# A change to a kernel

A Trainium2 kernel in Tile. Each change is traced through the code before it is run; then its result is given, and at the end why.

## The inputs

From the reference program:

~~~python
D_MODEL = 1024
BATCH = 1
SEQ = 2048
DEPTH = 1
CHUNK = 64
D_S5 = D_MODEL // 2
D_RWKV = D_MODEL - D_S5
S5_GROUP = 16
S5_GROUPS = D_S5 // S5_GROUP
S5_STATE = 64
RWKV_HEAD = 64
RWKV_HEADS = D_RWKV // RWKV_HEAD
W_RANK = 64
A_RANK = 64
G_RANK = 128
N_RW_COLS = 3 * D_RWKV + W_RANK + A_RANK + G_RANK
N_PROJ = D_S5 + N_RW_COLS
D_FF = 4 * D_MODEL
RMS_EPS = 1e-6
GN_EPS = 64e-5
DT_MIN = 1e-3
DT_MAX = 1e-1
kernel_name = "hymba_s5_rwkv7_sandwich_block"
_first_inputs = setup_inputs
_narrow_inputs = setup_inputs
~~~

The reference program's inputs, by name, type and shape:

~~~text
x: float32 [1, 2048, 1024]
g_pre_mix: float32 [1, 1024]
w_in: float32 [1, 1024, 2304]
s5_lam_re: float32 [1, 32, 64]
s5_lam_im: float32 [1, 32, 64]
s5_log_dt: float32 [1, 32]
s5_b_re: float32 [1, 32, 64, 16]
s5_b_im: float32 [1, 32, 64, 16]
s5_c_re: float32 [1, 32, 16, 64]
s5_c_im: float32 [1, 32, 16, 64]
s5_d: float32 [1, 512]
s5_w_glu: float32 [1, 512, 512]
s5_b_glu: float32 [1, 512]
rw_mu: float32 [1, 1792]
rw_w0: float32 [1, 512]
rw_w_up: float32 [1, 64, 512]
rw_a0: float32 [1, 512]
rw_a_up: float32 [1, 64, 512]
rw_g_up: float32 [1, 128, 512]
rw_k_k: float32 [1, 512]
rw_k_a: float32 [1, 512]
rw_r_k: float32 [1, 8, 64]
rw_gn_w: float32 [1, 512]
rw_gn_b: float32 [1, 512]
w_out: float32 [1, 1024, 1024]
g_post_mix: float32 [1, 1024]
g_pre_mlp: float32 [1, 1024]
w_ff_up: float32 [1, 1024, 4096]
w_ff_down: float32 [1, 4096, 1024]
g_post_mlp: float32 [1, 1024]
~~~

## The kernel

This version passes the check below. Parts that the changes do not touch are left out, as marked.

~~~python
import collections
import heapq
import math
from contextlib import ExitStack
import numpy as np
import concourse.bass as bass
import concourse.tile as tile
from concourse import mybir
F32 = mybir.dt.float32
F32R = mybir.dt.float32r
I32 = mybir.dt.int32
AF = mybir.ActivationFunctionType
ALU = mybir.AluOpType
AX = mybir.AxisListType
PSUM = bass.MemoryType.PSUM
DRAM = bass.MemoryType.DRAM
SEQ, DM, DFF = 2048, 1024, 4096
BLK = 512
# ... lines 19 to 30 left out
NPAR = _o
# ... lines 32 to 44 left out
def constants():
    c = np.zeros((128, NCON), np.float32)
    p = np.arange(128)
    def put(n, v):
        o, w = CO[n]
        c[:, o:o + w] = v
# ... lines 51 to 65 left out
    put("kc", kc)
# ... lines 67 to 71 left out
class Engine:
    def __init__(self, chip, name, eng):
        self.chip, self.name, self.eng = chip, name, eng
    def __getattr__(self, op):
        def f(*args, **kw):
            outs, ins = [], []
            for i, v in enumerate(args):
                if isinstance(v, bass.AP):
                    (ins if i else outs).append(v)
            for k, v in kw.items():
                if isinstance(v, bass.AP):
                    (outs if k in ("out", "accum_out") else ins).append(v)
            if self.chip.peek is not None:
                self.chip.peek.append((self.name, outs, ins))
                return
            getattr(self.eng, op)(*args, **kw)
            self.chip.count(self.name, op, outs, ins, kw)
        return f
class Chip:
    def __init__(self, nc):
        self.nc, self.peek = nc, None
        self.free, self.ready, self.used = collections.defaultdict(float), {}, {}
        for n in ("tensor", "vector", "scalar", "gpsimd", "sync"):
# ... lines 95 to 101 stand in the diff
        if e == "tensor":
# ... lines 103 to 109 stand in the diff
            two = psum or op not in ("tensor_scalar", "tensor_copy", "memset")
            return 66 + (1.04 if two else 0.53) * n
        if e == "scalar":
            return (50 if psum else 93) + 0.835 * n + 90 * isinstance(kw.get("bias", kw.get("scale")), bass.AP)
        if e == "gpsimd":
            return 150.0 * n if kw.get("op") == ALU.pow else 70 + 2.26 * n
        return 470
# ... lines 117 to 119 left out
    def needy(self, margin):
        t = self.free["tensor"]
        k = int(t / self.TICK)
        need = (self.WARM - self.cols[k]) * (0.42 if self.cols[k - 1] >= self.WARM else 0.84)
        left = (k + 1) * self.TICK - t
        return 0 < need and left - margin < need <= left
    def pe(self, t, d, op, outs, ins, kw):
        x = ins[0] if op == "transpose" else kw["rhs"]
        n = x.shape[0] / 128 * (x.free_size() if x.dtype == F32R else (2 if op == "transpose" else 4) * outs[0].free_size())
# ... lines 129 to 143 left out
    def count(self, e, op, outs, ins, kw):
        t = self.free[e]
        for x in ins + outs:
            if x.name in self.ready:
                r, w = self.ready[x.name]
                if e != "sync" or w != "sync" or x in ins:
                    r += self.delay(e, w)
                    t = max(t, r)
        for x in outs:
            old = self.old.pop(x.name, None)
            for r, w in (self.used.get(x.name, (0, e)), self.used.get(old, (0, e)), self.ready.get(old, (0, e))):
# ... lines 155 to 160 stand in the diff
            n = outs[0].nbytes
            self.dma = max(self.dma, t + 1150) + (n() if callable(n) else n) / 357
            end = self.dma + 780
        for x in ins:
            if x.name not in self.used or self.used[x.name][0] < end:
                self.used[x.name] = (end, e)
        for x in outs:
            self.ready[x.name] = (max(end, self.ready.get(x.name, (0,))[0]), e)
        if e != "sync":
            self.last = max(self.last, end)
D, NL, SR, TR, GR = 4, 2, 6, 14, 3
B1, B2 = 388.68856151740107, 3001.992325578925
ORDER, ORDER0 = 'ugkrv', 'krugv'
# ... lines 174 to 183 stand in the diff
        kw = {} if space is None else {"space": space}
        return (ctx or self.ctx).enter_context(self.tc.tile_pool(name=name, bufs=bufs, **kw))
    def tt(self, *shape, ring="t", spare=0):
        pool, bufs, width, live = self.rings[ring]
        while True:
            busy = set()
            for e in self.eq:
# ... lines 191 to 194 left out
            if len(live) < bufs - spare:
                break
# ... lines 197 to 207 left out
    def take(self, *shape):
# ... lines 209 to 212 left out
        raise RuntimeError("no room")
    def close(self, *xs):
        for x in xs:
            self.closed.add(x.name)
    def t(self, pool, shape, tag, dt=F32, bufs=None):
        kw = {} if bufs is None else {"bufs": bufs}
        x = pool.tile(list(shape), dt, tag=tag, name=tag, **kw)
        self.reuse(x, pool, tag, bufs or pool.bufs)
        return x
    def reuse(self, x, pool, tag, n):
# ... lines 223 to 225 left out
        q.append(x.name)
    def setup(self):
        nc, a = self.nc, self.a
        self.cp = self.pool("const")
        self.wp = self.pool("w", 3)
        self.ap = self.pool("act", 8)
        self.dr = self.pool("dram", space=DRAM)
# ... lines 233 to 237 left out
        par = self.t(self.cp, [128, NPAR], "par")
        self.par = lambda n, j=0: par[:, PCOL[n] + j:PCOL[n] + j + 1]
        self.parw = lambda n, w: par[:, PCOL[n]:PCOL[n] + w]
        self.loads = [(con, a["con"]), (par, a["par"])]
        self.rstd2 = self.t(self.cp, [128, 16], "rstd2")
        self.hT = self.t(self.dr, [DM, SEQ], "hT")
        self.yT = self.t(self.dr, [512, SEQ], "yT")
        self.uT = self.t(self.dr, [512, 8, SEQ // 8], "uT")
# ... lines 246 to 252 stand in the diff
        self.s5c = self.t(self.dr, [16, 128, 2, 256], "s5c")
        self.s5k = self.t(self.cp, [128, 7, 32], "s5k")
        self.s5d = self.t(self.cp, [16, 32], "s5d")
    def derived(self):
# ... lines 257 to 260 left out
        for n, src, w, m, b in (("omu", "mu", 14, -1.0, 1.0), ("w0h", "w0", 4, 0.5, 0.0), ("a0h", "a0", 4, 0.5, 0.0),
                                ("kah", "ka", 4, 0.5, 0.0), ("ka1", "ka", 4, -0.5, 1.0), ("bgh", "bglu", 4, 0.5, 0.0)):
            self.der[n] = d[:, o:o + w]
            steps.append((self.der[n], self.parw(src, w), m, b))
            o += w
        raws = []
        for n in ("wa_up", "g_up"):
            raw = self.t(self.ep, [128, BLK], "xc_", bufs=2).rearrange("p (a b) -> p a b", b=128)
            nc.sync.dma_start(out=raw, in_=a[n].rearrange("p (a b) -> p a b", b=128))
            raws.append(raw)
# ... lines 271 to 274 left out
        yield self.par("mu")
# ... lines 276 to 278 left out
        yield raws[0]
        for x, o in ((wh, 0), (ah, 64)):
            y, lo = raws[0][o:o + 64], wal[o:o + 64]
            nc.scalar.copy(x[0:64], y)
            nc.scalar.copy(x[64:128], y)
            nc.vector.tensor_tensor(out=lo, in0=y, in1=x[o:o + 64].bitcast(F32), op=ALU.subtract)
            yield
        yield raws[1]
# ... lines 287 to 293 stand in the diff
        ops, nc.peek = nc.peek, None
# ... lines 295 to 301 stand in the diff
                yield flag
    def fire(self, *flags):
        for flag in flags:
            self.done[flag] = self.nc.last
    def bank(self, tag, shape=(128, BLK), flag=None):
        ring, pool, n = self.banks[tag]
        while len(ring) == n and not self.done.get(ring[0], 1e12) <= self.now:
# ... lines 309 to 311 left out
        ring.append(flag)
        return self.t(pool, shape, tag)
    def elem(self):
# ... lines 315 to 321 stand in the diff
                t = nc.free[e]
                for x in own:
                    if x in nc.ready:
# ... lines 325 to 330 stand in the diff
            pi |= ins
            po |= outs
        return best
    def merge(self, streams):
        nc = self.nc
        t0 = max(nc.free.values()) if self.kept else 0.0
        h = self.kept + [[g, t0, i, None] for i, g in enumerate(streams)]
        while any(x not in self.kept for x in h) or self.eq:
            r = [x for x in h if x[3] is None]
            b = BURST if nc.needy(MARGIN) else 0.0
            x = min(r, key=lambda x: (x[1] - (b if x[0].__name__ in DENSE else 0.0)
                                      + OFFSETS.get(x[0].__name__, 0.0), x[2])) if r else None
            e = self.elem()
# ... lines 344 to 349 stand in the diff
                    self.fire(flag)
            elif x is None:
                raise RuntimeError([(y[0].__name__, y[3]) for y in h])
            else:
                g = x[0]
                nc.last = self.now = x[1]
# ... lines 356 to 362 left out
                if v is None:
                    x[1] = nc.last + (0 if g.__name__ in ("preps", "toks", "gramss") else SLACK)
                elif isinstance(v, float):
                    x[1] = nc.last + v
                elif v == "poll":
                    x[1] += 50
                    if x[1] > max(nc.free.values()) + 1e5:
                        raise RuntimeError([(y[0].__name__, y[3]) for y in h])
                elif v == "vector":
                    x[1] = max(x[1], nc.free[v])
                elif isinstance(v, bass.AP):
                    x[1] = max(x[1], nc.ready[v.name][0])
                elif v in self.done:
                    x[1] = max(nc.last, self.done[v] + SLACK)
                else:
                    x[3] = v
                    x[1] = nc.last
# ... lines 380 to 383 left out
    def split(self, hi, lo, src, scale=None, eng=None):
        nc = self.nc
        if scale is None:
            nc.scalar.activation(out=hi, in_=src, func=AF.Copy)
            (eng or nc.vector).tensor_tensor(out=lo, in0=src, in1=hi.bitcast(F32), op=ALU.subtract)
        else:
            nc.scalar.activation(out=hi, in_=src, func=AF.Copy, scale=scale)
# ... lines 391 to 416 stand in the diff
        nc = self.nc
        for i in range(nw):
            yield from self.need(("ws", self.wi))
            whi, wlo = self.whl.pop(self.wi)
            for k in range(4):
                if first is not None:
                    yield from self.need(first + (4 * i + k,))
                x = act[4 * i + k]
                f, l = i == 0 and k == 0, i == nw - 1 and k == 3
                nc.tensor.matmul(ps, lhsT=whi[:, k], rhs=x[0], start=f, stop=False)
                yield
                nc.tensor.matmul(ps, lhsT=whi[:, k], rhs=x[1], start=False, stop=False)
                yield
                nc.tensor.matmul(ps, lhsT=wlo[:, k], rhs=x[0], start=False, stop=l)
                if flag:
                    self.fire(flag + (4 * i + k,))
                if k == 3:
                    self.fire(("wu", self.wi))
                    self.wi += 1
# ... lines 436 to 442 left out
    def bcast(self, r4, flag, o=None):
        nc = self.nc
        ps = yield from self.bank("gr", flag=flag)
        for tt in range(4):
            dg = self.t(self.sm, [128, 128], "diag", bufs=2 if self.dyn else 1)
# ... lines 448 to 456 left out
    def phase1(self, blocks=NB):
        nc, a = self.nc, self.a
        cx = ExitStack()
        with cx:
# ... lines 461 to 464 left out
            self.pmm = self.pool("pmm", 2, PSUM, cx)
            self.pgr = self.pool("pgr", GR, PSUM, cx)
            self.ppo = self.pool("ppo", 1, PSUM, cx)
            self.pcu = self.pool("pcu", 2, PSUM, cx)
# ... lines 469 to 471 left out
            self.look, self.dyn = 12, False
# ... lines 473 to 478 left out
            h = self.t(p1, [128, 768], "sub")
            self.g16 = h.rearrange("p (n t) -> p n t", t=48)
            self.sub = [h[0:64, 256 * i:256 * i + 256].rearrange("p (a b) -> p a b", b=16) for i in range(3)]
            self.yc = self.t(p1, [128, 16, 32], "yc")
            self.st = [self.t(p1, [128, 2, 64], f"st{j}") for j in range(2)]
            order = []
            for b in range(blocks):
                order += [16, 17]
                for j in range(4):
                    order += [{"k": 8, "r": 4, "u": 0, "v": 12}[o] + j for o in (ORDER if b or j else ORDER0) if o in "kruv"]
            self.rb = {}
            self.lanes = [(self.t(p1, [128, 4, 256], f"lm{i}"), self.t(p1, [128, 2, 256], f"lt{i}")) for i in range(NL)]
            self.xs = [self.take(128, BLK) for _ in range(8)]
            for k, x in enumerate(self.xs):
                nc.sync.dma_start(out=x, in_=a["xT"][k * 128:(k + 1) * 128, 0:BLK])
            for x, src in self.loads:
                nc.sync.dma_start(out=x, in_=src)
# ... lines 496 to 504 stand in the diff
                self.wl += (glu + out[0::2] if b + 1 < NB else out)
# ... lines 506 to 512 stand in the diff
                        self.s5_tables(), self.s5_lane(0), self.s5_lane(1), self.s5_lane(2), self.s5_lane(3), self.rwouts(), self.zfirst()])
    def chains(self):
        for u in self.units:
# ... lines 516 to 525 left out
    def inputs(self):
        yield from self.first()
# ... lines 528 to 531 left out
    def first(self):
# ... lines 533 to 556 left out
        act = self.nact = []
        for k in range(8):
            x = xs[k]
# ... lines 560 to 566 stand in the diff
            yield "vector"
    def toks(self):
        for u in self.units:
# ... lines 570 to 600 left out
    def act_split(self, b):
# ... lines 602 to 605 left out
        def load(k):
            xs[k] = self.t(self.ep, [128, BLK], "xc_", bufs=2)
            nc.sync.dma_start(out=xs[k], in_=a["xT"][k * 128:(k + 1) * 128, t0:t0 + BLK])
        load(0)
        load(1)
        for k in range(8):
            yield from self.need(("act", b - 1, k))
            xc = xs.pop(k)
            yield xc
            nc.vector.scalar_tensor_tensor(out=xc, in0=xc, scalar=self.par("gpm", k), in1=self.rb[b],
# ... lines 616 to 622 stand in the diff
            self.fire(("in", b, k))
            yield "vector"
    def proj(self, flag, last=None, first=None):
        ps = yield from self.bank("mm", flag=flag)
        yield from self.product(ps, self.act, 2, last, first)
        return ps
    def shifted(self, ps, m, flag=None):
# ... lines 630 to 632 left out
        t1 = yield from self.tt(128, BLK)
        mu = self.par("mu", i)
        def f1():
            nc.scalar.activation(out=t1, in_=ps, func=AF.Copy, scale=self.der["omu"][:, i:i + 1])
        def f2():
            nc.vector.scalar_tensor_tensor(out=o[:, 1:], in0=ps[:, :BLK - 1], scalar=mu, in1=t1[:, 1:],
                                           op0=ALU.mult, op1=ALU.add)
            nc.vector.scalar_tensor_tensor(out=o[:, 0:1], in0=self.carry[:, i:i + 1], scalar=mu, in1=t1[:, 0:1],
                                           op0=ALU.mult, op1=ALU.add)
            nc.vector.tensor_copy(self.carry[:, i:i + 1], ps[:, BLK - 1:BLK])
        self.later(f1)
        self.later(f2, flag)
        self.close(t1)
        return o
    def rank_up(self, n, x, j, ps):
        mm, (whi, wlo) = self.nc.tensor.matmul, self.lora[n]
        if n == "g":
            for i, (w, y) in enumerate(((whi, x[0]), (wlo, x[0]), (whi, x[1]))):
                mm(ps, lhsT=w[:, j], rhs=y, start=i == 0, stop=i == 2)
        else:
            mm(ps, lhsT=whi[:, j], rhs=x, start=True, stop=False)
            mm(ps, lhsT=wlo[:, j], rhs=x[0:64] if n == "w" else x[64:128], start=False, stop=True)
    def block(self):
        nc, L = self.nc, self.later
        yield from self.need(("in", self.ub, 0))
        self.act = self.nact
        ps = yield from self.proj(("xwa", self.ub), first=("in", self.ub))
        xwa = yield from self.shifted(ps, 16, ("xwa", self.ub))
        self.wa = (self.t(self.ep, [128, BLK], "wahi", F32R), self.t(self.ep, [128, BLK], "walo", F32R))
        L(lambda: nc.scalar.activation(out=xwa[0:64], in_=xwa[0:64], func=AF.Tanh))
        for x, y, h, l in zip(self.wa, (xwa[0:64], xwa[64:128]), (0, 64), (64, 0)):
# ... lines 664 to 670 stand in the diff
        self.xg = (self.t(self.ep, [128, BLK], "ghi", F32R), self.t(self.ep, [128, BLK], "glo", F32R))
        L(lambda: nc.scalar.activation(out=xg, in_=xg, func=AF.Tanh, scale=0.5))
        L(lambda: nc.vector.tensor_scalar(out=xg, in0=xg, scalar1=0.5, scalar2=0.5, op0=ALU.mult, op1=ALU.add))
        L(lambda: self.split(*self.xg, xg), ("xg", self.ub))
        self.close(xg)
    def tok_be(self, u):
# ... lines 677 to 681 left out
        for q in range(2):
            bet.append(self.t(self.up, [128, 4, 128], "bet", bufs=D))
# ... lines 684 to 690 left out
    def prep(self, u):
        nc, L = self.nc, self.later
        ep, up = self.ep, self.up
        b, j, s = u["b"], u["j"], u["s"]
        self.ub = b
        ch = lambda x: x.rearrange("p (c t) -> p c t", c=8)
        fl = lambda x: x.rearrange("p c t -> p (c t)")
# ... lines 698 to 704 stand in the diff
        psw = yield from gr("th")
        self.rank_up("w", self.wa[0], j, psw)
# ... lines 707 to 711 left out
        self.rank_up("a", self.wa[1], j, psa)
# ... lines 713 to 823 left out
    def grams(self, u):
        nc, L, up = self.nc, self.later, self.up
# ... lines 826 to 833 left out
        wr, lb, at = u["wr"], u["lb"], u["at"] = [], [], []
# ... lines 835 to 913 left out
    def inverse(self, u):
        nc, ep, s = self.nc, self.ep, u["s"]
        yield from self.need(("yd", s))
        at, yd, yc, g16, half = u["at"], u["yd"], self.yc, self.g16, self.half[u["j"] % 2]
# ... lines 918 to 928 left out
        def transpose(n):
            xc = self.t(ep, [128, 16, 32], "xc")
# ... lines 931 to 935 left out
        xc = transpose(128)
# ... lines 937 to 958 left out
        xc = transpose(96)
# ... lines 960 to 1072 left out
    def s5_params(self):
# ... lines 1074 to 1079 left out
        R = [m.rearrange("p a b -> p (a b)")[:, 512 * i:512 * i + 512] for m, _ in self.lanes for i in range(2)]
# ... lines 1081 to 1090 left out
        def par(*gs):
            gs = list(gs)
            while gs:
                for g in list(gs):
                    try:
                        next(g)
                    except StopIteration:
                        gs.remove(g)
                yield
# ... lines 1100 to 1213 left out
        put = lambda e, t: nc.sync.dma_start(out=pd[:, e], in_=t)
# ... lines 1215 to 1224 left out
        def factors():
# ... lines 1226 to 1249 left out
            x1, x2, t1, t2 = R[4:8]
# ... lines 1251 to 1502 left out
    def rwouts(self):
        nc = self.nc
        yield from self.need(*(("act", self.blocks - 1, k) for k in range(8)))
        A = [(self.t(self.ap, [128, BLK], "ahi", F32R), self.t(self.ap, [128, BLK], "alo", F32R)) for _ in range(4)]
        L = self.later
        for b in range(NB - 1):
            yield from self.need(*(("yT", 4 * b + j) for j in range(4)))
            for k in range(4):
# ... lines 1511 to 1513 left out
                L(lambda y=y, hi=hi: nc.scalar.activation(out=hi, in_=y, func=AF.Copy))
                L(lambda y=y, hi=hi, lo=lo: nc.vector.tensor_tensor(out=lo, in0=y, in1=hi.bitcast(F32), op=ALU.subtract),
                  ("rwi", b, k))
                self.close(y)
            for m in range(8):
                ps = yield from self.bank("mm", flag=("rwo", b, m))
                yield from self.product(ps, A, 1, first=("rwi", b))
# ... lines 1521 to 1524 left out
    def phase2(self):
        nc = self.nc
        cx = ExitStack()
        with cx:
            self.sm = self.pool("small2", 2, ctx=cx)
            self.look, self.dyn = 40, True
            self.rings = {"t": (self.pool("tmp2", 73, ctx=cx), 73, 512, set())}
            pmm = self.pool("pmm2", 6, PSUM, cx)
            pgr = self.pool("pgr2", 2, PSUM, cx)
# ... lines 1534 to 1540 stand in the diff
            self.fraw, self.fop = {}, {}
            self.plan()
            self.merge([self.dense(), self.posts(), self.hns(), self.finals(), self.rwin(), self.s5in(),
                        self.f_loads(), self.f_combine(), self.x_loads(), self.x_splits()])
    def hl(self):
        x = yield from self.tt(128, BLK)
        y = yield from self.tt(128, BLK)
        return x, y
    def zfirst(self):
        self.zact, self.z2 = ([[] for _ in range(NB)] for _ in range(2))
# ... lines 1551 to 1555 left out
    def s5in(self):
        for b in range(1, NB):
            if b >= 2:
                yield from self.need(("go", b - 2))
            for k in range(4):
                hi, lo = yield from self.hl()
                yield from self.zin(b, k, hi.bitcast(F32R), lo.bitcast(F32R))
    def zin(self, b, k, hi, lo):
        nc, L = self.nc, self.later
# ... lines 1565 to 1583 left out
        nc, L = self.nc, self.later
# ... lines 1585 to 1603 left out
        for hf in range(2):
            for fg in range(16):
                yield from self.ffup(hf, fg)
        for hf in range(2):
# ... lines 1608 to 1612 left out
    def glu(self, b):
        nc, L = self.nc, self.later
# ... lines 1615 to 1646 left out
        nc, L = self.nc, self.later
# ... lines 1648 to 1684 left out
    def posts(self):
        nc, L = self.nc, self.later
        for b in range(NB):
# ... lines 1688 to 1690 left out
            for m in range(8):
                x = yield from self.tt(128, BLK)
                nc.sync.dma_start(out=x, in_=self.a["xT"][128 * m:128 * m + 128, cols])
                xs.append(x)
# ... lines 1695 to 1697 left out
            yield from self.tsum(ss, ("ms", b), r4)
            rb = yield from self.bcast(r4, ("mb", b))
            sq = yield from self.hl()
            for m in range(8):
                x, h, q = xs[m], self.mix[b][m], ss if m == 0 else sq[m % 2]
                L(lambda h=h, m=m, rb=rb: nc.vector.scalar_tensor_tensor(out=h, in0=h, scalar=self.par("gpost", m), in1=rb,
# ... lines 1704 to 1714 left out
            yield from self.tsum(ss, ("hs", b), self.rstd2[:, 4 * b:4 * b + 4])
            self.close(ss, *sq)
            self.fire(("h", b))
# ... lines 1718 to 1723 stand in the diff
        for hf in range(2):
            rb = []
            for tb in range(2):
# ... lines 1727 to 1729 left out
                rb.append((yield from self.bcast(self.rstd2[:, 4 * b:4 * b + 4], ("hb", b), o)))
            for k in range(4):
# ... lines 1732 to 1734 left out
                for kk in (k, 4 + k):
                    for tb in range(2):
                        b = 2 * hf + tb
                        yield from self.need(("hw", b, kk))
# ... lines 1739 to 1789 stand in the diff
        for i, (src, at, room, name, fixed) in enumerate(self.feed):
            yield from self.need(src)
            if room:
                yield from self.need(room)
            if i >= 6:
                yield from self.need(("xs", i - 6))
            if fixed:
# ... lines 1797 to 1819 stand in the diff
            if i:
                yield from self.need(("fc", i - 1))
            x = {}
            for n in ("A21", "A22", "A11", "A12"):
                if n in ("A21", "A11"):
                    if i == 0:
                        yield from self.need(("ws", len(self.wl) - 1))
                    x[n] = self.t(self.wp, [128, 4, 128], "raw")
                else:
                    x[n] = yield from self.tt(128, 4, 128)
                nc.sync.dma_start(out=x[n], in_=s[("A11", "A12", "A21", "A22").index(n)])
# ... lines 1831 to 1833 left out
    def f_combine(self):
        nc = self.nc
        yield from self.need(("wu", len(self.wl) - 1))
        n = 0
        for i in range(len(self.sets)):
            x = {}
            for b in ("A21", "A22", "A11", "A12"):
                yield from self.need(("fl", i, b))
                x[b] = self.fraw.pop(("w", i, b))
# ... lines 1843 to 1848 left out
                if b == "A11":
                    break
            for name, _, _ in self.SEQ:
# ... lines 1852 to 1858 stand in the diff
                if name == "S2":
                    x["S2"] = yield from self.tt(128, 4, 128)
                    nc.vector.tensor_tensor(out=x["S2"], in0=x["S1"], in1=x["A11"], op=ALU.subtract)
                    yield
                elif name == "S3":
                    x["S3"] = x["A21"]
                    nc.vector.tensor_tensor(out=x["S3"], in0=x["A11"], in1=x["A21"], op=ALU.subtract)
                    self.fire(("fc", i))
                    yield
                elif name == "A12":
                    yield from self.need(("fl", i, "A12"))
                    x["A12"] = self.fraw.pop(("w", i, "A12"))
                elif name == "S4":
                    x["S4"] = x["S2"]
                    nc.vector.tensor_tensor(out=x["S4"], in0=x["A12"], in1=x["S2"], op=ALU.subtract)
                    self.close(x["A12"])
                    yield
                src = x[name]
                yield src
                self.split(hi, lo, src, eng=self.either())
                if name in ("S1", "A22", "S4"):
                    self.close(src)
# ... lines 1881 to 1884 left out
    def mms(self, ps, w, x, first, last):
        nc = self.nc
        nc.tensor.matmul(ps, lhsT=w[0], rhs=x[0], start=first, stop=False, skip_group_check=True)
# ... lines 1888 to 1899 left out
    def ffup(self, hf, fg):
        nc, L = self.nc, self.later
# ... lines 1902 to 1904 left out
        for j, (_, _, bn) in enumerate(self.SEQ):
# ... lines 1906 to 1916 left out
            if fg == 15:
                for k in range(4):
                    x = self.fop.pop(("x", hf, j, k))
                    if 4 * j + k >= 8:
                        self.close(*x)
                self.fire(("xu", hf, j))
# ... lines 1923 to 1934 left out
            else:
# ... lines 1936 to 1939 left out
                else:
                    L(lambda r=r, m=m, p=ps: add(r, m, p), ("bk", s, bn))
                    L(lambda r=r: nc.scalar.activation(out=r, in_=r, func=AF.Relu))
# ... lines 1943 to 1950 stand in the diff
        acc = self.acc[hf]
        first, last = g == 0, g == 7
        into = {0: "16", 1: "16", 2: "75", 3: "75", 4: "11", 5: "74", 6: "53"}
        for e in range(2):
# ... lines 1955 to 1957 left out
            for j, (_, _, bn) in enumerate(self.SEQ):
                if j < 4:
                    bank[bn] = yield from self.bank("mm", flag=("bk", s, bn))
# ... lines 1961 to 1968 left out
                if mp == 3:
                    for i in range(2):
                        n = f0 + 2 * j + i
                        x = self.fop.pop(("f", n))
                        if n % self.NFEED >= 8:
# ... lines 1974 to 1977 left out
                flag = ("mid" if j in (0, 2, 3) else "bk", s, bn)
                if first and j not in (1, 3):
                    a = acc[mp, into[j]] = yield from self.tt(128, BLK)
                    L(lambda a=a, p=ps: nc.scalar.copy(a, p), flag)
# ... lines 1982 to 1993 left out
    def fsum(self, hf, m, tb, y, end):
        nc, L = self.nc, self.later
# ... lines 1996 to 2001 left out
        else:
            end = end and m == 7 - tb
# ... lines 2004 to 2006 left out
        nc, L = self.nc, self.later
        for hf in range(2):
# ... lines 2009 to 2044 left out
def host_inputs(I):
# ... lines 2046 to 2054 left out
    o["w_in"] = tiles(I["w_in"][0], 8)
    o["w_glu"] = tiles(I["s5_w_glu"][0], 4)
    o["w_out"] = tiles(I["w_out"][0], 8)
# ... lines 2058 to 2067 left out
    two = lambda x, y: np.concatenate([x, y], 0)
# ... lines 2069 to 2092 left out
~~~

## The check

Each version is built for the chip and then run in the instruction-level simulator with its race detector on. The run must end, and the outputs must be finite and agree with the reference within bounds. A version can fail by a data race, a semaphore race, a deadlock, NaN or inf, wrong values, a read of memory that it has not written, or a refusal by the build. The simulator fills memory that was never written with NaN and refuses most reads of bytes that still belong to an earlier tile. Tile gives a tile its slot at its first write; tiles of one tag take their slots in the order in which the code first writes them, while other ready work may be reordered; a deadlock over slots is found when the kernel is built. The race detector takes semaphore waits and drains, with what follows from them, as order. Queue order serves between TensorE's matmuls and transposes, except in the row-tile case below; on another engine it does not order a compute instruction's write after an earlier compute instruction's read, whatever the distance. It also counts as data races, when nothing orders them, two engines on one PSUM bank and 32-partition quadrant, reads included; two matmuls from different row tiles of one tiling mode into one bank and quadrant; and two Pool instructions in which different Q7 cores both read or both write the same 16 partitions, the cores being counted from each operand's start partition. A wait on an engine's compute instruction covers its earlier compute instructions. Most reads of SBUF or PSUM bytes last written under another tensor's name are refused, padding included.

## Change 1, to the kernel above

~~~diff
--- before.py
+++ after.py
@@ -95,7 +95,20 @@
             setattr(self, n, Engine(self, n, getattr(nc, n)))
         self.old, self.dma = {}, 0.0
         self.last, self.cols = 0.0, collections.defaultdict(float)
-        self.pass_ = 0.42
+        self.held = []
+    def claim(self, t, d, take=True):
+        self.held = [h for h in self.held if h[1] > self.last - 5000]
+        for a, b in self.held:
+            if t + d <= a:
+                break
+            t = max(t, b)
+        if take:
+            self.held.append((t, t + d))
+            self.held.sort()
+        return t
+    def shares(self, e, op, ins):
+        n = sum(x.space != PSUM and x.free_size() > 1 for x in ins)
+        return e == "gpsimd" and n > 0 or e == "vector" and (n > 1 or n == len(ins) == 1 and op in ("tensor_scalar", "tensor_copy"))
     def price(self, e, op, outs, ins, kw):
         n = max(x.free_size() for x in outs[:1] + ins)
         psum = any(x.space == PSUM for x in ins)
@@ -103,7 +116,7 @@
             if op == "transpose":
                 return 0.84 * outs[0].free_size()
             n = kw["rhs"].free_size()
-            return self.pass_ * n if kw["rhs"].dtype == F32R else 1.68 * max(n, kw["lhsT"].free_size())
+            return 0.455 * n if kw["rhs"].dtype == F32R else 1.68 * max(n, kw["lhsT"].free_size())
         if e == "vector":
             if op == "reciprocal":
                 return 70 + 6.25 * n
@@ -155,6 +168,8 @@
                 r = r if w == e else r + self.delay(e, w)
                 t = max(t, r)
         d = self.price(e, op, outs, ins, kw)
+        if self.shares(e, op, ins):
+            t = self.claim(t, d)
         end = self.pe(t, d, op, outs, ins, kw) if e == "tensor" else t + d
         self.free[e] = end
         if e == "sync":
@@ -174,10 +189,12 @@
 SLACK, BURST, MARGIN = 199, 3017.2141520289756, 218
 DENSE = ('preps', 'rwouts')
 OFFSETS = {'s5_tables': -42, 's5_params': -636, 'norms': 352, 'inputs': -39, 'finals': 189, 'rwouts': -897, 'substitutes': -68, 'dense': -786, 'posts': -468, 'hns': 688, 's5_lane': 899, 'chains': -22, 'zfirst': 166, 'inverses': 214, 's5_setup': 208, 'toks': 77, 'gramss': -173}
+KEPT = ("w_in", "heads")
 class K:
     def __init__(self, tc, a, out):
         self.tc, self.nc, self.a, self.out = tc, Chip(tc.nc), a, out
         self.ctx = ExitStack()
+        self.urgent = 0
         self.eq, self.done, self.closed, self.slots = [], {}, set(), {}
         self.kept = [[self.w_loads(), 0.0, 5.3, None], [self.w_splits(), 0.0, 5.6, None]]
     def pool(self, name, bufs=1, space=None, ctx=None):
@@ -246,7 +263,7 @@
         self.sT = self.t(self.dr, [512, 8, SEQ // 8], "sT")
         self.mixT = [self.t(self.dr, [DM, BLK], f"mixT{b}") for b in range(NB - 1)]
         self.xT = [self.t(self.dr, [7, 4, 128, BLK], f"xT{i}") for i in range(2)]
-        self.fT = [self.t(self.dr, [16, 7, 128, BLK], f"fT{i}") for i in range(2)]
+        self.fT = [self.t(self.dr, [16, 7, 2, 128, BLK], f"fT{i}") for i in range(2)]
         self.pd = self.t(self.dr, [128, 9, 512], "pd")
         self.tz = [self.t(self.dr, [2, 128, 128], f"tz{i}") for i in range(4)]
         self.s5m = self.t(self.dr, [16, 128, 4, 256], "s5m")
@@ -287,7 +304,7 @@
         self.split(gh, gl, raws[1])
         nc.scalar.copy(bd, self.con("bd"))
         self.fire("lora")
-    def later(self, f, flag=None, first=False):
+    def later(self, f, flag=None, first=False, urgent=False):
         nc = self.nc
         nc.peek = []
         f()
@@ -295,7 +312,14 @@
         ins, outs = ({x.name for o in ops for x in o[i]} for i in (2, 1))
         own = {x.name for x in ops[0][2]} | {x.name for x in ops[0][1]}
         soon = first or any(x.space == PSUM for x in ops[0][2])
-        self.eq.append((f, flag, ops[0][0], ins, outs, own, soon))
+        e, o, x = ops[0]
+        d = nc.price(e, "tensor_tensor", o, x, {}) if nc.shares(e, "tensor_tensor", x) else 0
+        step = (f, flag, e, ins, outs, own, soon or urgent, d)
+        if urgent:
+            self.eq.insert(self.urgent, step)
+            self.urgent += 1
+        else:
+            self.eq.append(step)
     def need(self, *flags):
         for flag in flags:
             if flag not in self.done or self.done[flag] > self.now:
@@ -315,7 +339,7 @@
         nc = self.nc
         best = None
         pi, po = set(), set()
-        for i, (f, flag, e, ins, outs, own, soon) in enumerate(self.eq):
+        for i, (f, flag, e, ins, outs, own, soon, d) in enumerate(self.eq):
             if i == self.look:
                 break
             if not (ins & po or outs & pi or outs & po):
@@ -325,6 +349,8 @@
                         t = max(t, nc.ready[x][0] + nc.delay(e, nc.ready[x][1]))
                     if x in outs and x in nc.used and nc.used[x][1] != e:
                         t = max(t, nc.used[x][0] + nc.delay(e, nc.used[x][1]))
+                if d:
+                    t = nc.claim(t, d, False)
                 p = t - soon * (B2 if self.dyn else B1)
                 if best is None or p < best[2]:
                     best = (t, i, p)
@@ -344,6 +370,7 @@
             if e and (x is None or e[0] <= x[1]):
                 f, flag = self.eq[e[1]][:2]
                 del self.eq[e[1]]
+                self.urgent -= e[1] < self.urgent
                 nc.last = e[0]
                 f()
                 if flag:
@@ -391,26 +418,46 @@
             nc.vector.scalar_tensor_tensor(out=lo, in0=src, scalar=scale, in1=hi.bitcast(F32),
                                            op0=ALU.mult, op1=ALU.subtract)
     def w_loads(self):
-        for i, src in enumerate(self.wl):
-            if i >= 3:
-                yield from self.need(("ws", i - 3))
-            raw = self.t(self.wp, [128, 4, 128], "raw")
-            self.nc.sync.dma_start(out=raw, in_=src)
-            self.wraw[i] = raw
+        raws = []
+        for i, (key, src) in enumerate(self.wl):
+            d = self.wkept.get(key)
+            if d:
+                yield from self.need(("wk", key))
+                if i >= 3:
+                    yield from self.need(("wu", i - 3))
+                yield from self.need(("wa", i - 1))
+                w = self.t(self.wp, [128, 2, 4, 128], "whl", F32R)
+                self.fire(("wa", i))
+                self.nc.sync.dma_start(out=w.bitcast(F32), in_=d)
+            else:
+                if len(raws) >= 3:
+                    yield from self.need(("ws", raws[-3]))
+                raws.append(i)
+                w = self.t(self.wp, [128, 4, 128], "raw")
+                self.nc.sync.dma_start(out=w, in_=src)
+            self.wraw[i] = w, d
             self.fire(("wd", i))
             yield
     def w_splits(self):
-        for i in range(len(self.wl)):
+        last = {key: i for i, (key, _) in enumerate(self.wl)}
+        for i, (key, _) in enumerate(self.wl):
             yield from self.need(("wd", i))
-            if i >= 3:
-                yield from self.need(("wu", i - 3))
-            raw = self.wraw.pop(i)
-            yield raw
-            hi = self.t(self.wp, [128, 4, 128], "whi", F32R)
-            lo = self.t(self.wp, [128, 4, 128], "wlo", F32R)
-            v, g = self.nc.free["vector"], self.nc.free["gpsimd"]
-            self.split(hi, lo, raw, eng=self.nc.vector if self.dyn and v < g + 300 else self.nc.gpsimd)
-            self.whl[i] = (hi, lo)
+            w, d = self.wraw.pop(i)
+            if not d:
+                if i >= 3:
+                    yield from self.need(("wu", i - 3))
+                raw = w
+                yield raw
+                w = self.t(self.wp, [128, 2, 4, 128], "whl", F32R)
+                self.fire(("wa", i))
+                self.split(w[:, 0], w[:, 1], raw, eng=self.either())
+                if i < last[key] and key[0] in KEPT:
+                    d = self.wkept[key] = self.t(self.dr, [128, 2, 4, 128], "%s%d_%d" % key)
+                    self.nc.sync.dma_start(out=d, in_=w.bitcast(F32))
+                    self.fire(("wk", key))
+            else:
+                yield w
+            self.whl[i] = w[:, 0], w[:, 1]
             self.fire(("ws", i))
             yield
     def product(self, ps, act, nw, flag=None, first=None):
@@ -496,9 +543,11 @@
             for x in self.half + [self.g16, self.yc] + self.st:
                 nc.gpsimd.memset(x, 0.0)
             two = lambda w, ms: [w[m][:, 4 * i:4 * i + 4] for m in ms for i in range(2)]
-            self.wl = two(a["w_in"], order)
-            glu = [a["w_glu"][m] for m in range(4)]
-            out = two(a["w_out"], range(8))
+            keyed = lambda n, ms: [((n, m, i), a[n][m][:, 4 * i:4 * i + 4]) for m in ms for i in range(2)]
+            self.wl = keyed("w_in", order)
+            glu = [(("w_glu", m, 0), a["w_glu"][m]) for m in range(4)]
+            out = keyed("w_out", range(8))
+            out[1::2] = [(("heads", m, 1), x) for m, (_, x) in enumerate(out[1::2])]
             self.wl += out[1::2] * (NB - 1)
             self.wl += glu
             for b in range(NB):
@@ -506,7 +555,7 @@
             up = [[w for m in (2 * fg, 2 * fg + 1) for w in two(a["w_up"], (m,))] for fg in range(16)]
             down = [[a["w_down"][g, q, i] for i in range(4)] for g in range(8) for q in range(2)]
             self.sets = up + up + down + down
-            self.wi, self.wraw, self.whl = 0, {}, {}
+            self.wi, self.wraw, self.whl, self.wkept = 0, {}, {}, {}
             self.units = [dict(b=b, j=j, s=4 * b + j) for b in range(blocks) for j in range(4)]
             self.blocks = blocks
             self.merge([self.derived(), self.chains(), self.norms(), self.inverses(), self.substitutes(), self.toks(), self.inputs(), self.gramss(), self.preps(), self.s5_params(), self.s5_setup(),
@@ -560,7 +609,7 @@
             nc.vector.scalar_tensor_tensor(out=x, in0=x, scalar=self.par("gpm", k), in1=self.rb[0], op0=ALU.mult, op1=ALU.mult)
             hi = self.t(self.ap, [128, BLK], "ahi", F32R)
             lo = self.t(self.ap, [128, BLK], "alo", F32R)
-            self.split(hi, lo, x, eng=nc.gpsimd if k % 2 else nc.vector)
+            self.split(hi, lo, x, eng=self.either())
             act.append((hi, lo))
             self.close(x)
             self.fire(("in", 0, k))
@@ -616,7 +665,7 @@
                                            op0=ALU.mult, op1=ALU.mult)
             hi = self.t(self.ap, [128, BLK], "ahi", F32R)
             lo = self.t(self.ap, [128, BLK], "alo", F32R)
-            self.split(hi, lo, xc, eng=nc.gpsimd if k % 2 else nc.vector)
+            self.split(hi, lo, xc, eng=self.either())
             act.append((hi, lo))
             if k < 6:
                 load(k + 2)
@@ -664,7 +713,7 @@
             hi, lo = x[h:h + 64], x[l:l + 64]
             L(lambda y=y, hi=hi: nc.scalar.copy(hi, y))
             L(lambda y=y, hi=hi, lo=lo: nc.vector.tensor_tensor(out=lo, in0=y, in1=hi.bitcast(F32), op=ALU.subtract),
-              ("wa", self.ub) if h else None)
+              ("wa", self.ub, h))
         self.close(xwa)
         ps = yield from self.proj(("xg0", self.ub))
         xg = yield from self.shifted(ps, 17, ("xg0", self.ub))
@@ -698,7 +747,7 @@
         gr = lambda flag: self.bank("gr", flag=(flag, s))
         if j == 0:
             yield from self.block()
-        yield from self.need(("wa", b))
+        yield from self.need(("wa", b, 0), ("wa", b, 64))
         th = yield from self.tt(128, BLK)
         w = yield from self.tt(128, BLK)
         ta = yield from self.tt(128, BLK)
@@ -1534,7 +1583,6 @@
             self.banks = {"mm": (collections.deque(), pmm, 6), "gr": (collections.deque(), pgr, 2)}
             self.mhalf = self.t(self.sm, [128, 8], "mhalf", bufs=1)
             nc.vector.memset(self.mhalf, -0.5)
-            nc.pass_ = 0.455
             self.yact, self.mix, self.mixs = ([[] for _ in range(NB)] for _ in range(3))
             self.hs = [None] * NB
             self.acc, self.fs, self.ys = [{}, {}], {}, [{}, {}]
@@ -1718,6 +1766,7 @@
     SEQ = (("A11", "B11", "a"), ("S2", "T2", "b"), ("S3", "T3", "c"), ("S1", "T1", "d"),
            ("A12", "B21", "a"), ("A22", "T4", "c"), ("S4", "B22", "d"))
     NOPS, NFEED = 8, 21
+    EARLY = (0, 1, 2, 4, 6)
     def hns(self):
         nc, L = self.nc, self.later
         at = {b: i for i, (_, b, _) in enumerate(self.SEQ)}
@@ -1739,51 +1788,58 @@
                         y = yield from self.tt(128, BLK)
                         nc.sync.dma_start(out=y, in_=self.hT[128 * kk:128 * kk + 128, BLK * b:BLK * b + BLK])
                         L(lambda y=y, kk=kk, r=rb[tb]: nc.vector.scalar_tensor_tensor(
-                            out=y, in0=y, scalar=self.par("gpmlp", kk), in1=r, op0=ALU.mult, op1=ALU.mult))
+                            out=y, in0=y, scalar=self.par("gpmlp", kk), in1=r, op0=ALU.mult, op1=ALU.mult), urgent=not hf)
                         x.append(y)
-                yield from self.sums(x, lambda n: self.xT[hf][at[n], k], lambda n: ("xt", hf, at[n], k))
+                yield from self.sums(x, lambda n: [self.xT[hf][at[n], k]], lambda n: ("xt", hf, at[n], k), not hf)
                 yield
             self.close(*rb)
-    def sums(self, x, to, flag):
-        nc, L = self.nc, self.later
+    def sums(self, x, to, flag, urgent=False):
+        nc = self.nc
+        L = lambda *a: self.later(*a, urgent=urgent)
         b11, b12, b21, b22 = x
-        def put(n, y):
+        def put(n, y, end):
             d = to(n)
-            L(lambda: nc.sync.dma_start(out=d, in_=y), flag(n))
-        sub = lambda o, y, z: L(lambda: nc.vector.tensor_tensor(out=o, in0=y, in1=z, op=ALU.subtract))
-        put("B11", b11)
+            if len(d) == 1:
+                L(lambda: nc.sync.dma_start(out=d[0], in_=y), flag(n))
+            else:
+                hi, lo = yield from self.hl()
+                L(lambda: nc.scalar.activation(out=hi.bitcast(F32R), in_=y, func=AF.Copy))
+                L(lambda: nc.vector.tensor_tensor(out=lo.bitcast(F32R), in0=y, in1=hi, op=ALU.subtract))
+                L(lambda: nc.sync.dma_start(out=d[0], in_=hi))
+                L(lambda: nc.sync.dma_start(out=d[1], in_=lo), flag(n))
+                self.close(hi, lo)
+            if end:
+                self.close(y)
+        def sub(o, y, z):
+            L(lambda: nc.vector.tensor_tensor(out=o, in0=y, in1=z, op=ALU.subtract))
         t1 = yield from self.tt(128, BLK)
         sub(t1, b12, b11)
-        self.close(b11)
+        yield from put("B11", b11, True)
         t2 = yield from self.tt(128, BLK)
         sub(t2, b22, t1)
-        put("T2", t2)
         sub(b12, b22, b12)
-        put("T3", b12)
-        self.close(b12)
-        put("T1", t1)
-        self.close(t1)
-        put("B21", b21)
+        yield from put("T2", t2, False)
+        yield from put("T3", b12, True)
+        yield from put("T1", t1, True)
         t4 = yield from self.tt(128, BLK)
         sub(t4, b21, t2)
-        self.close(b21, t2)
-        put("T4", t4)
-        self.close(t4)
-        put("B22", b22)
-        self.close(b22)
+        self.close(t2)
+        yield from put("B21", b21, True)
+        yield from put("T4", t4, True)
+        yield from put("B22", b22, True)
     def plan(self):
         f = self.feed = []
         for hf in range(2):
             for j in range(7):
                 for k in range(4):
-                    f.append((("xt", hf, j, k), self.xT[hf][j, k], ("xu", 0, j) if hf else None, ("x", hf, j, k), 4 * j + k < 8))
+                    f.append((("xt", hf, j, k), [self.xT[hf][j, k]], ("xu", 0, j) if hf else None, ("x", hf, j, k), 4 * j + k < 8))
         n = 0
         for hf in range(2):
             for g in range(8):
                 for j in range(7):
                     for i in range(2):
                         room = ("fu", n - self.NFEED) if n >= self.NFEED else ("xu", 1, min(6, n // 3))
-                        f.append((("ft", hf, 2 * g + i, j), self.fT[hf][2 * g + i, j], room, ("f", n), n % self.NFEED < 8))
+                        f.append((("ft", hf, 2 * g + i, j), [self.fT[hf][2 * g + i, j, p] for p in range(1 + (j in self.EARLY))], room, ("f", n), n % self.NFEED < 8))
                         n += 1
     def x_loads(self):
         nc = self.nc
@@ -1797,23 +1853,27 @@
                 hi, lo = (self.t(self.ap, [128, BLK], n, F32R) for n in ("ahi", "alo"))
             else:
                 hi, lo = (y.bitcast(F32R) for y in (yield from self.hl()))
-            nc.sync.dma_start(out=lo.bitcast(F32), in_=at)
+            if len(at) == 2:
+                nc.sync.dma_start(out=hi.bitcast(F32), in_=at[0])
+            nc.sync.dma_start(out=lo.bitcast(F32), in_=at[-1])
             self.fraw[i] = (hi, lo)
             self.fire(("xl", i))
             yield
     def x_splits(self):
         nc = self.nc
-        for i, (_, _, _, name, _) in enumerate(self.feed):
+        for i, (_, at, _, name, _) in enumerate(self.feed):
             yield from self.need(("xl", i))
             hi, lo = self.fraw.pop(i)
-            yield lo
-            self.split(hi, lo, lo.bitcast(F32), eng=self.either())
+            if len(at) == 1:
+                yield lo
+                self.split(hi, lo, lo.bitcast(F32), eng=self.either())
             self.fop[name] = (hi, lo)
             self.fire(("xs", i), name)
             yield
     def either(self):
         nc = self.nc
-        return nc.vector if nc.free["vector"] < nc.free["gpsimd"] + 300 else nc.gpsimd
+        v, g = (nc.claim(max(nc.free[e], nc.last), d, False) + d for e, d in (("vector", 600), ("gpsimd", 1230)))
+        return nc.vector if v < g + 100 else nc.gpsimd
     def f_loads(self):
         nc = self.nc
         for i, s in enumerate(self.sets):
@@ -1852,7 +1912,8 @@
                 if n >= self.NOPS:
                     yield from self.need(("fwu", n - self.NOPS))
                 if n % self.NOPS < 3:
-                    hi, lo = (self.t(self.wp, [128, 4, 128], t, F32R) for t in ("whi", "wlo"))
+                    w = self.t(self.wp, [128, 2, 4, 128], "whl", F32R)
+                    hi, lo = w[:, 0], w[:, 1]
                 else:
                     hi = (yield from self.tt(128, 4, 128)).bitcast(F32R)
                     lo = (yield from self.tt(128, 4, 128)).bitcast(F32R)
@@ -1943,8 +2004,9 @@
                 L(lambda r=r: nc.scalar.activation(out=r, in_=r, func=AF.Square))
         self.close(m)
         self.fire(("up", hf, fg))
-        yield from self.sums((t[4], t[6], t[5], u), lambda n: self.fT[hf][fg, [y for _, y, _ in self.SEQ].index(n)],
-                             lambda n: ("ft", hf, fg, [y for _, y, _ in self.SEQ].index(n)))
+        at = {y: i for i, (_, y, _) in enumerate(self.SEQ)}
+        yield from self.sums((t[4], t[6], t[5], u), lambda n: [self.fT[hf][fg, at[n], i] for i in range(1 + (at[n] in self.EARLY))],
+                             lambda n: ("ft", hf, fg, at[n]))
     def ffdown(self, hf, g, q):
         nc, L = self.nc, self.later
         f0 = 14 * (8 * hf + g)
~~~

### Trace

1. The hunks, in order.
- `Chip`: `claim`, `shares`, `held`, and a fixed 0.455 price. These feed the Python cost model.
- `count`, `elem`: call `claim`.
- `KEPT`, `self.urgent`.
- `fT` in DRAM grows to `[16, 7, 2, 128, BLK]`.
- `later` gains `urgent`, which inserts at index `self.urgent`; `merge` decrements it.
- `w_loads`, `w_splits`: tags `whi` and `wlo` become one tag `whl` of `[128, 2, 4, 128]` F32R in pool `wp` (3 bufs). Split weights are cached in DRAM tiles. New flags are `("wk", key)` and `("wa", i)`.
- `wl` entries get keys.
- `first`, `act_split`: the engine comes from `either()`.
- `block`, `prep`: the flag `("wa", b)` becomes `("wa", b, h)`.
- `EARLY`, `hns`, `sums`, `plan`, `x_loads`, `x_splits`, `ffup`: five of seven `fT` feed operands are split before the DRAM round trip.
- `either`, `f_combine`: the latter uses `whl`.

2. Space. `whi` plus `wlo` took 2 × 3 × 2 KiB = 12 KiB per partition. `whl` takes 3 × 4 KiB = 12 KiB, the same. `fT` and the cache tiles lie in DRAM. The extra `hl()` tiles come from the fixed ring `tmp2` of 73.

3. Flag names. Does `("wa", i)` of the weight streams meet the LoRA flag? The old LoRA flag had two fields. The new ones have three, `("wa", b, 0)` and `("wa", b, 64)`, and `prep` needs both. `("wa", 0)` and `("wa", 0, 0)` are different keys, so the two families stay apart.

4. Which path does each weight take? `d = self.wkept.get(key)` is read when `w_loads` reaches entry i. One block has 18 columns × 2 = 36 `w_in` entries, and NB = 2048/512 = 4.
- i = 0..35: raw path. The split stores the cache, since `i < last[key]`.
- i = 36: key `("w_in",16,0)`. `w_loads` passed `("ws", 32)` at i = 35, so split 0 is done and `d` is set.
- i = 71: its key was split within 0..35. By i = 37 `w_loads` has needed `("wa", 35)` and then `("wu", 35)` at i = 38, which implies `("ws", 35)`.
- `heads`, i = 144..151: raw path. At i = 152 the key is the one of 144, and `("ws", 148)` was needed at i = 151, so it is set.
- i = 159 has the key of 151, whose split ended before `("wu", 151)` was needed at 154.
- Were a key still unset, the entry would take the raw path, which gives the same values.

5. Order of first writes on tag `whl`. Two generators now allocate it, so can they write out of order?
- A cached entry i needs `("wa", i - 1)`. A split entry fires that flag at its `self.t`, then runs `self.split` with no yield between, so the write of i-1 is emitted before the DMA of i.
- A raw entry after cached ones (i = 144): `w_splits` needs `("wd", 143)` first, which fires after DMA 143.
- Slot reuse: entry i takes the slot of i-3 and needs `("wu", i - 3)` on both paths. `product` fires that after the last matmul on those weights.
- The raw ring is guarded by `("ws", raws[-3])`.
Allocation order equals use order, which leaves no slot cycle here.

6. The cache bytes. `dma_start(out=d, in_=w.bitcast(F32))` reads both halves after `split` wrote `w[:, 0]` and `w[:, 1]`. The whole tile `d` is written and later read under its own name, and Tile draws the DMA-to-DMA wait on that tile. Both sides are float32, so the sync queue casts nothing. The Trainium skill, DMA: Bandwidth & Descriptors, restricts casts to the GpSimd queue and says a float32r destination always casts; here the destination is viewed as F32. The name format `"%s%d_%d" % key` fits the three-field keys and yields distinct tags.

7. Is a matmul operand written by a DMA legal? A cached `w` is an F32R tile whose only writer is `dma_start(out=w.bitcast(F32), in_=d)`, and `product` reads it as `lhsT`. The same holds for `hi` and `lo` in `x_loads` when `len(at) == 2`. Before the change every such operand was last written by a compute op with an F32R output. The values are the bits that such an op produced, so the product is unchanged. Whether the build checks the producer's dtype, the Trainium skill does not say. This stays open as a possible refusal, with no printed line that forces it.

8. `sums`, with the reordered steps.
- `t1 = b12 - b11`, then B11 is put.
- `t2 = b22 - t1`, then `b12 = b22 - b12` in place, after `t1` read the old `b12`.
- T2, T3 and T1 are put; `t4 = b21 - t2`; B21, T4 and B22 follow.
The values match the old ones. Each `close` follows the last queued reader: `b11` after its put, `t1` after T1, `t2` after `t4`. `elem` holds a step back when it conflicts by name with an earlier queued one.

9. Feed shapes. The SEQ indices are B11 0, T2 1, T3 2, T1 3, B21 4, T4 5, B22 6. `ffup` and `plan` both use `range(1 + (j in EARLY))`.
- j = 3 and 5: plane 0 only is written and read through `at[-1]`, then split.
- j = 0, 1, 2, 4, 6: plane 0 goes to `hi` and plane 1 to `lo`.
No unwritten plane is read. The flag sits on the `d[1]` store. Can the `d[0]` store be emitted later? Both have the tile `fT` among their outs, and `outs & po` keeps them in queue order, so the flag covers both.

10. The in-put split. `lo = y - hi` reads `hi` through its F32 view and writes F32R, as `split` does. Both SBUF inputs start at partition 0. Its conflicts with the `sub` ops are ordered by Tile.

11. `urgent`, used only for hf = 0 in `hns`. Urgent steps jump ahead of queued normal steps, so can one overtake a writer of its input?
- Inputs: `y` comes from a DMA emitted directly, after `("hw", b, kk)`.
- `rb[tb]` comes from `bcast`, whose closing lines are left out; whether it queues its evacuation without `urgent` cannot be read here.
- Among themselves the urgent steps keep their order: insert at `self.urgent`, increment, and decrement on deletion below that index.
- The ring accounting in `tt` scans `self.eq` for busy tiles; its body is partly left out.

12. `either()` picks Vector or GpSimd for SBUF-only subtracts in `first`, `act_split` and `w_splits`. No operand there is in PSUM, and all start at partition 0, so each Q7 core keeps its own 16 partitions.

13. Ring pressure. Each `ffup` now takes up to ten more `tmp2` tiles, two at a time, closed at once and freed when the queued steps are emitted.

14. Weighing. No printed line shows a certain fault. The possible ones, ranked: a refusal of the DMA-written F32R operand (step 7), an urgent read of `rb` before its evacuation (step 11), and a stall on the ring. The riskiest new access is the DMA into a `whl` slot, closed by `need(("wu", i - 3))` and `need(("wa", i - 1))`. The forecast is a pass.

Verdict before the run: it passes the check (chance of passing: 66 in 100).

### Result

The version passed the check. It also gave the right result on a Trainium2 chip.

## Why change 1 passed

A near version read memory that it had not written, or went out of bounds:

~~~text
RuntimeError: Attempt to read data for sbuf tensor wahi_3035 (id: 444) accessed memory that's potentially conflicting with
  - wahi_433 (line 236, 
~~~

From that version to this one:

~~~diff
--- before.py
+++ after.py
@@ -714,5 +714,5 @@
             L(lambda y=y, hi=hi: nc.scalar.copy(hi, y))
             L(lambda y=y, hi=hi, lo=lo: nc.vector.tensor_tensor(out=lo, in0=y, in1=hi.bitcast(F32), op=ALU.subtract),
-              ("wa", self.ub) if h else None)
+              ("wa", self.ub, h))
         self.close(xwa)
         ps = yield from self.proj(("xg0", self.ub))
@@ -748,5 +748,5 @@
         if j == 0:
             yield from self.block()
-        yield from self.need(("wa", b))
+        yield from self.need(("wa", b, 0), ("wa", b, 64))
         th = yield from self.tt(128, BLK)
         w = yield from self.tt(128, BLK)
~~~

The riskiest place is the flag namespace. `self.done` is one dict, and the new weight streams run `self.fire(("wa", i))` for weight index i. In the near version the LoRA flag was still `("wa", self.ub)`, so `w_splits` at i = 0..3 fired the keys that `prep` awaits in `need(("wa", b))` for b = 0..3, before those blocks queued their LoRA steps. `need` then no longer waited for the queued `L(...)` steps that fill `wahi` and `walo`, and `rank_up("w", self.wa[0], j, psw)` could be emitted first. The message fits: a read of `wahi_3035` found bytes still under `wahi_433`, likely an earlier block's tile; the reader is likely the `rank_up` matmul, which the message does not name. The rule is the check's: most reads of SBUF or PSUM bytes last written under another tensor's name are refused.

The kernel before the change had the same two lines, protected because nothing else printed fired a two-field `"wa"` key. This version uses `("wa", self.ub, h)` and `need(("wa", b, 0), ("wa", b, 64))`: three fields cannot equal two, and both tiles are awaited. Each flag sits on a subtract that reads `hi`, so `elem` emits it after the copy into the same tile.

The trace in hindsight. One count was wrong: step 5 says that two generators allocate `whl`, but `f_combine` is a third; it starts only after its printed `need(("wu", len(self.wl) - 1))`, so the order that step 5 concludes still holds. Step 3 decided it: it asked whether `("wa", i)` meets the LoRA flag and closed on the three-field keys, the lines whose absence failed the near version. It did not spell out the early `rank_up` read, and step 14 ranked the `whl` DMA as riskiest instead. The result settles step 7 (the build accepted the DMA-written F32R operands, and the chip result was right), the `rb` doubt of step 11 and the ring stall of steps 13 and 14, for this schedule. Step 4 rested on left-out lines for NB = 4 and so for the index 144, step 11 on `bcast` and `tt`, step 10 on `tt` for the start partition.

To carry over. When a change adds a `fire`/`need` flag to a generator scheduler with one shared `done` dict, compare its key, name and field count, with every existing key over the real index ranges; a match can release a consumer before its queued writer is emitted.
